# A change to a kernel

A Trainium2 kernel in raw Bass. Each change is traced through the code before it is run; then its result is given, and at the end why.

## The inputs

From the reference program:

~~~python
D_MODEL = 1024
BATCH = 1
SEQ = 512
DEPTH = 1
N_MIXERS = 2
N_ATTN_LAYERS = (DEPTH + N_MIXERS - 1) // N_MIXERS
N_FOURIER_LAYERS = DEPTH // N_MIXERS
N_DIFF_HEADS = 8
DIFF_HEAD_DIM = D_MODEL // N_DIFF_HEADS // 2
DIFF_V_DIM = 2 * DIFF_HEAD_DIM
Q_BLOCK = 128
N_FOURIER_GROUPS = 4
FOURIER_GROUP_DIM = D_MODEL // N_FOURIER_GROUPS
N_EXPERT_GROUPS = 4
EXPERTS_PER_GROUP = 4
N_EXPERTS = N_EXPERT_GROUPS * EXPERTS_PER_GROUP
EXPERT_TOP_K = 2
D_EXPERT = D_MODEL // 2
N_ADA = 6
ADA_INIT_SCALE = 0.5
EPS = 1e-6
DEPTH_2 = 2
N_ATTN_HEADS = 8
HEAD_DIM = D_MODEL // 16
ATTN_DIM = N_ATTN_HEADS * HEAD_DIM
FORGET_BIAS_MEAN = 3.0
POOL_WINDOWS = (2, 4, 8, 16)
N_POOL_GROUPS = len(POOL_WINDOWS)
POOL_GROUP_DIM = D_MODEL // 8
POOL_DIM = N_POOL_GROUPS * POOL_GROUP_DIM
EVEN_IN_DIM = 3 * ATTN_DIM + N_ATTN_HEADS + POOL_DIM
EVEN_MIX_DIM = ATTN_DIM + POOL_DIM
CONV_DIM = D_MODEL
CONV_WIDTH = 31
D_FF = 2816
FFN_CONV_WIDTH = 3
N_EVEN = (DEPTH_2 + 1) // 2
def setup_inputs(seed=0):
    out = dict(first_inputs(seed))
    for name, value in second_inputs(seed + 1).items():
        if name != "x":
            out[name + "_2"] = value
    return out
def setup_inputs(seed=0):
    import zlib
    import numpy as np
    out = dict(_drawn_inputs(seed))
    spreads = {}
    factors = {'norm_mix': 5.969,
     'norm_ffn': 4.306,
     'attn_lam_q1': 200.0,
     'attn_lam_k1': 53.16,
     'attn_lam_q2': 8.0,
     'attn_lam_k2': 8.0,
     'attn_subln': 6.316,
     'router_group_b': 8.0,
     'router_expert_b': 8.0,
     'even_q_norm_g_2': 6.118,
     'even_k_norm_g_2': 4.964,
     'odd_dw_b_2': 3.254,
     'odd_ln_b_2': 6.627,
     'ffn_conv_b_2': 3.172}
    for name, (base, spread) in spreads.items():
        noise = np.random.default_rng([zlib.crc32(name.encode()), seed]).standard_normal(out[name].shape)
        drawn = base * np.exp(spread * noise) if base else spread * noise
        out[name] = __import__('jax').numpy.asarray(drawn.astype(out[name].dtype))
    for name, factor in factors.items():
        out[name] = (out[name] * factor).astype(out[name].dtype)
    return out
~~~

## The kernel

This version passes the check below. Parts that the changes do not touch are left out, as marked.

~~~python
from contextlib import ExitStack
import concourse.bass as bass
from concourse import mybir
F32 = mybir.dt.float32
F32R = mybir.dt.float32r
I32 = mybir.dt.int32
U32 = mybir.dt.uint32
ALU = mybir.AluOpType
ACT = mybir.ActivationFunctionType
AX = mybir.AxisListType
P = 128
T = 512
NT = T // P
D = 1024
KC = D // P
H = 8
DH = 64
NE = 16
NG = 4
# ... lines 20 to 22 left out
FC = FF // P
WIN = (2, 4, 8, 16)
TAPS = 31
# ... lines 26 to 28 left out
PARTS_M = 6
AHEAD_M = 4
FIELDS = 5
# ... lines 32 to 40 left out
BIG = 1e30
# ... lines 42 to 52 left out
LAST_TAPS = TAPS - SHIFTS * LAST_SETS
# ... lines 54 to 82 left out
class Stream:
# ... lines 84 to 86 left out
        self.before = before
# ... lines 88 to 101 left out
    def split_lo(self, dve, i, c):
        s = c % SLOTS
        dve.wait_ge(self.hi_done, i * SLOTS + (c + 1))
        dve.tensor_tensor(self.lo[:, s, :], self.raw[:, s, :], self.hi[:, s, :].bitcast(F32),
                          ALU.subtract).then_inc(self.lo_done, 1)
# ... lines 107 to 113 left out
class ExpertStream:
# ... lines 115 to 124 left out
    def split_hi(self, act, base, lap, c):
        loaded, before = self.loaded[c % RING]
        act.wait_ge(loaded, lap * 16 + (before + 16 * (c // RING + 1)))
        act.wait_ge(self.used, base + (c + 1))
        act.activation(self.hi[c % PARTS_M], self.ring[:, c % RING], ACT.Copy).then_inc(self.hi_done, 1)
    def split_lo(self, dve, base, c):
        dve.wait_ge(self.hi_done, base + (c + 1))
        dve.tensor_tensor(self.lo[c % PARTS_M], self.ring[:, c % RING], self.hi[c % PARTS_M].bitcast(F32),
                          ALU.subtract).then_inc(self.lo_done, 1)
# ... lines 134 to 139 left out
def build(nc, a, out):
    ctx = ExitStack()
    with ctx:
        def sb(name, shape, dt=F32, stack=ctx):
            return stack.enter_context(nc.sbuf_tensor(name, shape, dt))
# ... lines 145 to 154 left out
        w_hi = sb("w_hi", [P, SLOTS, 1024], F32R)
        w_lo = sb("w_lo", [P, SLOTS, 1024], F32R)
# ... lines 157 to 163 stand in the diff
            pos_first = sb("pos_first", [P, P], stack=st)[:, 0:NT]
        sb("tmp_at", [P, 4, T])
# ... lines 166 to 171 left out
        at_p = tmp
        junk = sb("junk", [P, 2, P])
        std, rstd = junk[:, 0], junk[:, 1]
        w_r = sb("w_r", [P, KC, NG + NE])
        rounds = sb("rounds", [P, 1], I32)
        rounds_f = sb("rounds_f", [P, 4])
        iota_r = sb("iota_r", [P, P])
# ... lines 179 to 193 left out
        r4 = o_roots[:].rearrange("p a t h -> p (a t h)")[:, 0:12 * NT].rearrange("p (a t) -> p a t", t=NT)
# ... lines 195 to 244 left out
        with ExitStack() as st:
            with ExitStack() as st2:
                sb("h_tok_at", [P, KC * T], stack=st2)
                h_tok = sb("h_tok", [P, NT, D], stack=st2)
# ... lines 249 to 252 left out
            e_hi = sb("e_hi", [P, KC, P], F32R, stack=st)
            e_lo = sb("e_lo", [P, KC, P], F32R, stack=st)
# ... lines 255 to 263 left out
            onehot = sb("onehot", [P, 2, NT, P], F32R, stack=st)
            lg = sb("lg", [P, NT, NG + NE], stack=st)
            r44 = sb("r44", [P, 8, NT, 4], stack=st)
            r16 = sb("r16", [P, 3, NT, NE], stack=st)
            pos = sb("pos", [P, 2, NT], stack=st)
            gates = sb("gates", [P, 2, NT], stack=st)
            gate_parts = sb("gate_parts", [P, 2, 2 * NT], F32R, stack=st)
            numbers = sb("numbers", [P, 2, 2, NT], stack=st)
            slot_table = sb("slot_table", [P, NE, FIELDS], stack=st)
            slot_gate = sb("slot_gate", [P, NE], stack=st)
            slot_rows_f = sb("slot_rows_f", [P, 2, NE], stack=st)
            slot_rows = sb("slot_rows", [P, 2, NE], U32, stack=st)
            slot_late = sb("slot_late", [P, LATE * NT], stack=st)
# ... lines 277 to 283 stand in the diff
            r_tok = e_y0[:, 12 * (NG + NE):12 * (NG + NE) + NT]
            gain_diag = [(e_silu, e_hid)[k // 4][:, k % 4 * P:(k % 4 + 1) * P] for k in range(KC)]
            wr_part = e_y0[:, 0:KC * (NG + NE)].rearrange("p (k n) -> p k n", k=KC)
            wr_sum = e_y0[:, KC * (NG + NE):(KC + 1) * (NG + NE)]
        h_dram = nc.dram_tensor("h_dram", (T, D), F32, kind="Internal").ap()
        s_dram = nc.dram_tensor("s_dram", (1, D), F32, kind="Internal").ap()
# ... lines 290 to 296 stand in the diff
            return 0 if g >= CARRY else g % 2 * 2
# ... lines 298 to 301 left out
        def square_at(j):
            return tmp[:, j] if j < 4 else prod[:, j - 4]
        def sum_bank(n):
            return 2 if n == 4 else SSQ
        def head_step(g):
            return g // 8, g % 2, g % 8 // 2
        def turned_at(t):
            return (0, 2, 4, 0)[t]
# ... lines 310 to 316 left out
        def C(name, i=0, w=None):
            s = CONST[name]
            return const[:, s] if w is None else const[:, s.start + i:s.start + i + w]
# ... lines 320 to 329 left out
        in_const, in_x, in_x1, in_param, in_c = sems("in_const in_x in_x1 in_param in_c")
# ... lines 331 to 334 left out
        sm = ExpertStream(sem, a["w_m"], ring, [w_hi[:, s] for s in range(SLOTS)] + [m_hi[:, s] for s in range(PARTS_M - SLOTS)],
# ... lines 336 to 350 left out
        h_turned, h_tok_done, shift_done, h_stored, router_mm = sems("h_turned h_tok_done shift_done h_stored router_mm")
        wr_step, bias_mm, gain_diag_done, shift_in, std_split = sems("wr_step bias_mm gain_diag_done shift_in std_split")
# ... lines 353 to 358 stand in the diff
        y_evicted, scattered, y_free, y_added, y_turned = sems("y_evicted scattered y_free y_added y_turned")
        y_loaded = in_ada
        late_step, late_hi_done, late_lo_done = lam_step, std_split, route_sel
# ... lines 362 to 383 left out
        def shifted_rows(p, g, first, sets):
            n = SHIFTS * (sets - 1) + T
            rows = glu[32 * g:32 * (g + 1), p, first:first + n]
# ... lines 387 to 389 left out
        def _(sp):
# ... lines 391 to 439 left out
            n_rounds = sp.value_load(rounds[0:1, 0:1], min_val=1, max_val=NT)
# ... lines 441 to 498 left out
        def _(act):
# ... lines 500 to 533 left out
            def hi_parts(at, bias=None, after={}):
                for k in range(KC):
                    act.wait_ge(t_done, at + k + 1)
                    if bias is None:
                        ins = act.activation(h_hi[:, k], tmp[:, k % 4], ACT.Copy)
                    else:
                        ins = act.activation(h_hi[:, k], tmp[:, k % 4], ACT.Identity, bias=bias(k))
# ... lines 541 to 579 left out
            def evict_qk(c, bank):
                h, key = (c - KC) // 2, c % 2
# ... lines 582 to 647 left out
            def gain_diagonals():
                act.wait_ge(mod_done, KC + 1)
                for k in range(KC):
# ... lines 651 to 664 stand in the diff
                act.activation(h_tok[:, t].rearrange("p (b c) -> p b c", b=2), ps[:, turned_at(t):turned_at(t) + 2], ACT.Copy,
                               scale=r_tok[:, t:t + 1]).then_inc(h_tok_done, 1)
# ... lines 667 to 674 stand in the diff
                act.wait_ge(e_turned, n + 3)
                act.activation(e_hi[:].rearrange("p (b k) c -> p b (k c)", b=2), ps[:, 0:2], ACT.Copy).then_inc(e_hi_done, 1)
            def gate_silu(base, c, n):
                sm.multiplied(act, base, c)
                act.wait_ge(hid_done, n + 1)
                act.activation(e_silu[:], ps[:, 2], ACT.Silu).then_inc(silu_done, 1)
            def hidden_hi(n):
                act.wait_ge(hid_turned, n + 2)
                act.activation(hid_hi[:].rearrange("p f c -> p (f c)"), ps[:, 4], ACT.Copy).then_inc(hid_hi_done, 1)
            def evict_y(base, c, n, s):
                sm.multiplied(act, base, c)
                act.wait_ge(y_free, n + 1)
                act.activation(e_y[s][:].rearrange("p (b c) -> p b c", b=2), ps[:, 5:7], ACT.Copy).then_inc(y_evicted, 1)
# ... lines 688 to 701 left out
            with act.Fori(0, n_rounds) as r:
                base, lap = r * (12 * NE), r * NE
                for c in range(AHEAD_M):
# ... lines 705 to 713 stand in the diff
                        gate_silu(base, 3, r * NE)
                expert_tokens_hi(r * NE + 1)
# ... lines 716 to 721 left out
            act.wait_ge(y_evicted, n_rounds * NE + 1)
            for j in range(LATE):
                act.activation(late_hi[:, j], e_y[j][:], ACT.Copy).then_inc(late_hi_done, 1)
# ... lines 725 to 728 left out
            act.activation(std, rms_t[:, 0], ACT.Sqrt, bias=C("eps2"), scale=1.0 / D).then_inc(std_done, 1)
            act.activation(rms_t[:, 1], ps[:, SSQ, 0:P], ACT.Sqrt, bias=C("eps"), scale=1.0 / D).then_inc(std_done, 1)
            act.sem_inc(sq_done, KC)
            act.wait_ge(w2_in, 32)
            act.activation(wf_hi[:], w_f[:], ACT.Copy).then_inc(wf_hi_done, 1)
# ... lines 734 to 738 left out
            act.activation(negc[0:H], ps[0:H, 4], ACT.Copy).then_inc(f_copied, 1)
            sb_.multiplied(act, 0, SLOTS - 1)
            for t in range(NT):
                act.activation(v2[:, t], ps[:, t], ACT.Copy).then_inc(v2_done, 1)
# ... lines 743 to 833 left out
            def ffn_act(f, n, t_at, i0, c0):
                rms_std(n)
                sb_.split_hi(act, i0, c0 + AHEAD)
                def up(it, first):
                    for c in range(SLOTS):
# ... lines 839 to 843 left out
                        act.activation(tmp[:, c], ps[:, c], ACT.Identity,
                                       scale=PR_at("ffn_w", it, 6, 3 * p + (f * 2 + val) * 3 * FC + 2),
# ... lines 846 to 918 left out
        def _(pe):
# ... lines 920 to 1024 left out
            def values(g):
# ... lines 1026 to 1060 left out
            def turn_scaled(k, t):
                return pe.matmul(ps[:, turned_at(t) + k // 4, k % 4 * P:(k % 4 + 1) * P], x[:, k, t * P:(t + 1) * P],
                                 gain_diag[k], start=(k % 4 == 0), stop=False, skip_group_check=True)
# ... lines 1064 to 1102 left out
            for m in range(2, KC):
# ... lines 1104 to 1106 left out
                for k in range(KC):
# ... lines 1108 to 1112 left out
                    if m == 4 and k == 3:
                        pe.wait_ge(in_param, 48)
                        pe.wait_ge(wr_step, 4)
                        pe.wait_ge(gain_diag_done, KC)
# ... lines 1117 to 1126 left out
            pe.wait_ge(x_new, KC)
            logits(KC - 1)
# ... lines 1129 to 1150 stand in the diff
            pe.wait_ge(route_sel, 3)
            pe.matmul(ps[:, RB, 0:NT * NE], C("before"), r16[:, 0], start=True, stop=False, skip_group_check=True)
            for d in range(1, NT + 1):
# ... lines 1154 to 1160 stand in the diff
            def slots_of(made):
                pe.wait_ge(onehot_done, made)
                for b in range(2 * NT):
                    last = pe.matmul(ps[:, SSQ, 0:NE * FIELDS], onehot[:, b // NT, b % NT],
# ... lines 1165 to 1171 stand in the diff
                for k in range(KC):
                    last = pe.transpose(ps[:, k // 4, k % 4 * P:(k % 4 + 1) * P], e_x[s][:, k * P:(k + 1) * P], C("ident"))
# ... lines 1174 to 1189 stand in the diff
                        pe.wait_ge(e_lo_done, second_half)
                    sm.ready(pe, base, c0 + b)
                    for j in range(2):
                        hi, lo = sm.parts(c0 + b, j, FE)
                        k = 2 * b + j
                        pe.matmul(ps[:, bank], e_hi[:, k], hi, start=(k == 0), stop=False, skip_group_check=True)
                        pe.matmul(ps[:, bank], e_lo[:, k], hi, start=False, stop=False, skip_group_check=True)
                        last = pe.matmul(ps[:, bank], e_hi[:, k], lo, start=False, stop=(k == KC - 1), skip_group_check=True)
                    last.then_inc(sm.used, 1)
# ... lines 1199 to 1204 left out
            def expert_down(base, c0, n):
                pe.wait_ge(hid_lo_done, n + 2)
                pe.wait_ge(y_evicted, n + 1)
                for f in range(FEC):
# ... lines 1209 to 1215 left out
                    last.then_inc(sm.used, 1)
# ... lines 1217 to 1227 left out
            pe.sem_inc(sm.used, PARTS_M)
            pe.sem_inc(e_turned, 2)
            pe.sem_inc(hid_turned, 1)
            pe.wait_ge(rounds_done, 1)
            n_rounds = pe.value_load(rounds[0:1, 0:1], min_val=1, max_val=NT)
            with pe.Fori(0, n_rounds) as r:
                n = r * NE
                gather_first(r)
                pe.wait_ge(first_lo, r + 5)
                pe.wait_ge(silu_done, n + 1)
# ... lines 1238 to 1241 left out
                with pe.Fori(0, NE // 2 - 1) as m:
                    pe.wait_ge(e_lo_done, r * NE + m * 2 + 3)
                    expert_pe(r, m * 2 + 1, r * (NE // 2 - 1) + m, 1)
                    pe.wait_ge(e_lo_done, r * NE + m * 2 + 4)
                    expert_pe(r, m * 2 + 2, r * (NE // 2) + m + 1, 0)
                pe.wait_ge(e_lo_done, r * NE + (NE + 1))
                expert_pe(r, NE - 1, 0, 1)
# ... lines 1249 to 1255 stand in the diff
            pe.wait_ge(y_added, NT)
            for k in LAST_FIRST:
                for t in range(NT):
                    pe.matmul(ps[:, k, t * P:(t + 1) * P], y_tok[:, 0, t, k * P:(k + 1) * P], C("ident"), start=(t == 0),
# ... lines 1260 to 1573 left out
        def _(dve):
# ... lines 1575 to 1577 left out
            def normalise(h_at, gain, bias=None, after={}):
# ... lines 1579 to 1581 left out
                def lo(k):
# ... lines 1583 to 1585 left out
                    else:
                        ins = dve.scalar_tensor_tensor(out=h_lo[:, k], in0=tmp[:, k % 4], scalar=bias(k),
# ... lines 1588 to 1720 left out
            sa.split_lo(dve, 6, SLOTS - 1)
            dve.wait_ge(in_param, 48)
            dve.wait_ge(late_done, 2 * KC)
            dve.tensor_tensor(wr_part, w_r[:], mod[:, 3 * KC:4 * KC].unsqueeze(2).broadcast_to([P, KC, NG + NE]), ALU.mult)\
# ... lines 1725 to 1732 stand in the diff
                    if m < 7:
                        late_column(6 + LAM_STEPSS // 2 + n + (3 * m if m < 2 else 2 * m + 2))
# ... lines 1735 to 1737 left out
                if m == 2:
# ... lines 1739 to 1742 left out
                    dve.tensor_tensor(w_r[:], w_r[:], scale2[:].unsqueeze(2).broadcast_to([P, KC, NG + NE]), ALU.mult)\
                       .then_inc(wr_step, 1)
                sa.multiplied(dve, 6, m)
                dve.scalar_tensor_tensor(out=x[:, m], in0=ps[:, p_bank(m)], scalar=mod[:, 2 * KC + m:2 * KC + m + 1],
# ... lines 1747 to 1767 stand in the diff
                return tok_table[:, :, :, at:at + 2].rearrange("p b e f -> p f b e")
            def for_both(values):
                return values.unsqueeze(3).broadcast_to([P, 2, 2 * NT, NE])
            chosen_twice = chosen.unsqueeze(1).broadcast_to([P, 2, 2 * NT, NE])
            for n in range(3):
                link(dve.tensor_copy(numbers[:, n // 2, n % 2], C("tok")))
            link(dve.tensor_scalar(numbers[:, 1, 1], C("tok"), float(T), None, ALU.add))
# ... lines 1775 to 1780 stand in the diff
            dve.wait_ge(router_mm, 1)
# ... lines 1782 to 1804 stand in the diff
            link(dve.reciprocal(gates[:, 0], r4[:, 10]))
            link(dve.tensor_tensor(gates[:, 1], gates[:, 0], r4[:, 9], ALU.mult))
            gate = gates[:].rearrange("p n t -> p (n t)")
# ... lines 1808 to 1836 stand in the diff
                                  e_hi[:].bitcast(F32).rearrange("p (b k) c -> p b (k c)", b=2), ALU.subtract)\
                   .then_inc(e_lo_done, 1)
            def hidden_lo(n):
                dve.wait_ge(hid_hi_done, n + 1)
                dve.tensor_tensor(hid_lo[:].rearrange("p f c -> p (f c)"), ps[:, 4],
                                  hid_hi[:].bitcast(F32).rearrange("p f c -> p (f c)"), ALU.subtract).then_inc(hid_lo_done, 1)
            def hidden(base, c, n, e):
                dve.wait_ge(silu_done, n + 2)
# ... lines 1845 to 1862 left out
            dve.sem_inc(hid_done, 1)
            dve.sem_inc(hid_lo_done, 1)
            dve.sem_inc(e_lo_done, 1)
            dve.wait_ge(rounds_done, 1)
# ... lines 1867 to 1872 stand in the diff
                dve.wait_ge(slot_idx, r * 3 + 1)
                dve.scalar_tensor_tensor(out=slot_rows_f[:], in0=over(slot_table[:, :, 2], 1, [P, 2, NE]), scalar=-4096.0,
                                         in1=slot_table[:, :, 0:2].rearrange("p e f -> p f e"), op0=ALU.mult, op1=ALU.add)\
                   .then_inc(slot_idx, 1)
# ... lines 1877 to 1890 stand in the diff
                    sm.split_lo(dve, base, c)
# ... lines 1892 to 1897 left out
                dve.tensor_scalar(iota_r[:], iota_r[:], float(P), None, ALU.add).then_inc(iota_done, 1)
                dve.wait_ge(iota_done, r + 2)
                first_wanted()
                slots_wanted()
            dve.wait_ge(sm.lo_done, n_rounds * (12 * NE) + RING)
            dve.sem_inc(sb_.lo_done, SLOTS)
# ... lines 1904 to 1906 left out
            dve.wait_ge(y_loaded[NT - 1], 16 + 32)
# ... lines 1908 to 1914 stand in the diff
            for j in range(LATE):
                dve.wait_ge(late_hi_done, NT + j + 1)
                dve.tensor_tensor(late_lo[:, j], e_y[j][:], late_hi[:, j].bitcast(F32), ALU.subtract).then_inc(late_lo_done, 1)
            gain = over(PR("norm_final"), 2, [P, KC, 32])
            dve.tensor_tensor(gain_sq, gain, gain, ALU.mult)
            for n, k in enumerate(LAST_FIRST):
# ... lines 1921 to 1923 left out
            sb_.split_lo(dve, 0, 0)
            dve.tensor_tensor(gain_e[:], PR("norm_final"), PR("even_norm"), ALU.mult)
            dve.wait_ge(sq_free, 4 + KC * 4)
            dve.tensor_scalar(rms_t[:, 3], ps[:, SSQ, 0:P], C("eps"), None, ALU.mult).then_inc(rms_step, 1)
            dve.wait_ge(rms_step, 1)
            dve.tensor_tensor(rms_t[:, 0], ps[:, SSQ, P:2 * P], rms_t[:, 3], ALU.add).then_inc(rms_step, 1)
            dve.wait_ge(std_done, 3)
            dve.reciprocal(rstd, std).then_inc(rstd_done, 1)
# ... lines 1932 to 1934 left out
            dve.tensor_tensor(wf_lo[:], w_f[:], wf_hi[:].bitcast(F32), ALU.subtract).then_inc(wf_done, 1)
# ... lines 1936 to 1945 left out
            dve.tensor_copy(sel[0:H, 0], const[0:H, CONST["ident"].start:CONST["ident"].start + 1].broadcast_to([H, P]))\
# ... lines 1947 to 2155 left out
            def last_taps():
# ... lines 2157 to 2159 left out
                for n in range(LAST_TAPS):
                    j = TAPS - LAST_TAPS + n
                    src, w, acc = glu[:, p, j:j + T], PR("dw_w", q * TAPS + j, 1), fresh[n % 2]
                    if n >= 2:
                        dve.wait_ge(dve_tap, before + n - 1)
                        ins = dve.scalar_tensor_tensor(out=conv[:, q] if n == LAST_TAPS - 1 else acc, in0=src, scalar=w, in1=acc,
                                                       op0=ALU.mult, op1=ALU.add)
                    elif n:
                        ins = dve.tensor_scalar(acc, src, w, None, ALU.mult)
                    else:
                        ins = dve.tensor_scalar(acc, src, w, PR("dw_b", q, 1), ALU.mult, ALU.add)
# ... lines 2171 to 2222 left out
            for k in range(KC):
# ... lines 2224 to 2230 left out
                if k == 1:
                    dve.wait_ge(hhi_done, 5 * KC + NG + 1)
                    dve.tensor_tensor(c_lo[:, 0], act_out[:, 0], c_hi[:, 0].bitcast(F32), ALU.subtract).then_inc(hlo_done, 1)
# ... lines 2234 to 2237 left out
        def _(pool):
            def settle(slot):
                return pool.tensor_tensor(pool_carrier[:, slot:slot + 1], C("one"), C("one"), ALU.mult)
            def add_squares(n):
                total = squares_of(n)
                for j in range(1, SUMMED):
# ... lines 2244 to 2246 left out
                    pool.tensor_tensor(total, tmp[:, 0] if j == 1 else total, tmp[:, j % 4], ALU.add).then_inc(sq_free, 2 if j == 1 else 1)
            pool.wait_ge(ada_step, 2 * 6)
            pool.memset(o[:, NT - 1], 0.0).then_inc(zeroed, 1)
# ... lines 2250 to 2256 stand in the diff
            pool.wait_ge(h_tok_done, NT)
            pool.memset(e_y[0][:], 0.0).then_inc(zeroed, 1)
# ... lines 2259 to 2271 left out
            def scatter(r, e, s, copied):
                pool.tensor_copy(dst_e[:, s:s + 1], column(slot_dst, e)).then_inc(idx_ready, 1)
                pool.wait_ge(idx_ready, copied)
                pool.wait_ge(y_evicted, r * NE + e + 2)
# ... lines 2276 to 2278 left out
            def scatter_late(r):
                pool.wait_ge(idx_ready, r * COPIES + 1)
                pool.wait_ge(y_evicted, r * NE + 1)
# ... lines 2282 to 2434 left out
    for name, key in (("ada_b", "ada_b"), ("norm_mix", "norm_mix"), ("norm_ffn", "norm_ffn"),
                      ("norm_final", "norm_final"), ("subln", "attn_subln"), ("even_norm", "even_norm_g_2"),
                      ("pool_scale", "even_pool_scale_2"), ("odd_norm", "odd_norm_g_2"), ("dw_b", "odd_dw_b_2"),
                      ("ln_g", "odd_ln_g_2"), ("ln_b", "odd_ln_b_2"), ("ffn_norm", "ffn_norm_g_2"),
                      ("ffn_b", "ffn_conv_b_2")):
# ... lines 2440 to 2476 left out
~~~

## The check

Each version is built for the chip and then run in the instruction-level simulator with its race detector on. The run must end, and the outputs must be finite and agree with the reference within bounds. A version can fail by a data race, a semaphore race, a deadlock, NaN or inf, wrong values, a read of memory that it has not written, or a refusal by the build. The simulator fills memory that was never written with NaN and refuses most reads of bytes that still belong to an earlier tile.

## Change 1, to the kernel above

~~~diff
--- before.py
+++ after.py
@@ -157,7 +157,7 @@
         with ExitStack() as st:
             tmp = sb("tmp", [P, 4, T], stack=st)
         with ExitStack() as st:
-            sb("first_of_at", [P, T], stack=st)
+            std_parts = sb("std_parts", [P, NT, P], F32R, stack=st)
             first_of = sb("first_of", [P, NT, P], F32R, stack=st)
             tok_table = sb("tok_table", [P, 2 * NT, NE, FIELDS], F32R, stack=st)
             pos_of = sb("pos_of", [P, 2, NT, NE], stack=st)
@@ -277,7 +277,9 @@
             dst_late = sb("dst_late", [P, LATE], U32, stack=st)
             slot_src, slot_dst = slot_rows[:, 0], slot_rows[:, 1]
             shift_read, shift_rows = e_x[1], e_y[1]
-            std_of = tmp[:, 0].rearrange("p (t c) -> p t c", t=NT)
+            row_kind = slot_table[:, 0:2].rearrange("p e f -> p (e f)")
+            hi_rows, lo_rows, with_hi = row_kind[:, 4:6], row_kind[:, 6:8], row_kind[:, 8:10]
+            std_lo_row, shift_lo_row = lo_rows[:, 1:2], lo_rows[:, 0:1]
             token_at = slot_late[:, 0:LATE * NT].rearrange("p (e t) -> p e t", e=LATE)
             late_hi, late_lo = m_hi, m_lo
             router_c = e_y0[:, 10 * (NG + NE):11 * (NG + NE)]
@@ -290,7 +292,7 @@
         y_dram = nc.dram_tensor("y_dram", (2 * T + LATE, D), F32, kind="Internal").ap()
         c_dram = nc.dram_tensor("c_dram", (H, T), F32, kind="Internal").ap()
         ps = ctx.enter_context(nc.psum_tensor("ps", [P, 8, T], F32))
-        SSQ, RB = 7, 6
+        SSQ, RB, FIRST = 7, 6, 4
         def o_bank(h):
             return SSQ if h < 5 or h == H - 1 else h - 5
         def s_bank(g):
@@ -353,6 +355,8 @@
         route, route_sel, route_exp, rounds_done = sems("route route_sel route_exp rounds_done")
         onehot_done, slots_done, slot_idx, iota_done, idx_ready = sems("onehot_done slots_done slot_idx iota_done idx_ready")
         first_turned, first_hi, first_lo = lam_mm, bias_mm, wr_step
+        rows_known, std_hi_done, row_parts = route, shift_in, gain_diag_done
+        ROW_STEPS = 5
         e_turned, e_hi_done, e_lo_done = sems("e_turned e_hi_done e_lo_done")
         silu_done, hid_done, hid_turned, hid_hi_done, hid_lo_done = sems(
             "silu_done hid_done hid_turned hid_hi_done hid_lo_done")
@@ -651,14 +655,19 @@
                     act.activation(gain_diag[k], C("ident"), ACT.Copy, scale=scale2[:, k:k + 1]).then_inc(gain_diag_done, 1)
             def shift_by_chunks():
                 act.wait_ge(shift_in, 32)
-                act.activation(shift_rows[:].rearrange("q (k p) -> q k p", k=KC), shift_read[:].rearrange("q (p k) -> q k p", k=KC),
-                               ACT.Copy).then_inc(shift_done, 1)
+                act.wait_ge(rows_known, ROW_STEPS)
+                by_chunks = shift_read[:].rearrange("q (p k) -> q k p", k=KC)
+                act.activation(e_hi[:], by_chunks, ACT.Copy).then_inc(shift_done, 1)
+                act.activation(shift_rows[:].rearrange("q (k p) -> q k p", k=KC), by_chunks, ACT.Copy, scale=shift_lo_row)\
+                   .then_inc(shift_done, 1)
             split_and_square(sa, 6, 0, KC - AHEAD, 1, 0, 2, {3: gain_diagonals, 6: shift_by_chunks})
             rms_std(1)
             act.wait_ge(std_done, 2)
-            for t in range(NT):
-                act.activation(std_of[:, t], std, ACT.Copy, scale=C("pick", t * P, 1)).then_inc(std_split, 1)
+            act.activation(std_parts[:, 0], std, ACT.Copy).then_inc(std_hi_done, 1)
+            act.activation(rstd, std, ACT.Copy, scale=std_lo_row).then_inc(std_hi_done, 1)
             act.activation(scrap[:, 1:2], ones[:, 0:1], ACT.Exp)
+            act.sem_inc(silu_done, 1)
+            act.sem_inc(y_evicted, 1)
             act.wait_ge(rstd_done, 2)
             for t in range(NT):
                 act.wait_ge(h_turned, t + 1)
@@ -667,8 +676,6 @@
                 if t < 2:
                     act.wait_ge(route_sel, t + 1)
                     act.activation((r44[:, 1], r4[:, 9])[t], (r44[:, 0], r4[:, 8])[t], ACT.Exp).then_inc(route_exp, 1)
-            act.sem_inc(silu_done, 1)
-            act.sem_inc(y_evicted, 1)
             act.wait_ge(rounds_done, 1)
             n_rounds = act.value_load(rounds[0:1, 0:1], min_val=1, max_val=NT)
             def expert_tokens_hi(n):
@@ -705,9 +712,9 @@
                     sm.split_hi(act, base, lap, c)
                     if c == 1:
                         act.wait_ge(first_turned, r + 2)
-                        act.activation(e_hi[:, 0:KC // 2].rearrange("p k c -> p (k c)"), ps[:, 0], ACT.Copy).then_inc(first_hi, 1)
+                        act.activation(e_hi[:, 0:KC // 2].rearrange("p k c -> p (k c)"), ps[:, FIRST], ACT.Copy).then_inc(first_hi, 1)
                 act.wait_ge(e_turned, r * NE + 3)
-                act.activation(e_hi[:, KC // 2:].rearrange("p k c -> p (k c)"), ps[:, 1], ACT.Copy).then_inc(e_hi_done, 1)
+                act.activation(e_hi[:, KC // 2:].rearrange("p k c -> p (k c)"), ps[:, FIRST + 1], ACT.Copy).then_inc(e_hi_done, 1)
                 for c in range(8):
                     sm.split_hi(act, base, lap, c + AHEAD_M)
                     if c == 5:
@@ -1129,22 +1136,23 @@
             rms_sum(1, KC - 1)
             for t in range(2):
                 turn_scaled(KC - 1, t)
-            for k in range(KC // 2):
-                turn_scaled(k, 2)
             pe.wait_ge(std_done, 2)
             pe.matmul(ps[:, SSQ, R_AT:R_AT + NT], std, C("pick").rearrange("p (t c) -> p t c", t=NT)[:, :, 0], start=True,
                       stop=True, skip_group_check=True).then_inc(rb_done, 1)
-            for k in range(KC // 2, KC):
+            for k in range(KC // 2):
                 turn_scaled(k, 2)
-            pe.wait_ge(shift_done, 1)
+            pe.wait_ge(row_parts, KC + 2)
             def add_shift(t):
-                pe.wait_ge(std_split, t + 1)
+                rows = slice(32 * t, 32 * (t + 1))
                 for b in range(2):
-                    last = pe.matmul(ps[:, turned_at(t) + b], std_of[:, t], shift_rows[:, b * T:(b + 1) * T], start=False,
+                    last = pe.matmul(ps[:, turned_at(t) + b], std_parts[rows, 1], e_lo[rows, b * NT:(b + 1) * NT], start=False,
                                      stop=True, skip_group_check=True)
                 last.then_inc(h_turned, 1)
             add_shift(0)
             add_shift(1)
+            for k in range(KC // 2, KC):
+                turn_scaled(k, 2)
+            add_shift(2)
             pe.wait_ge(h_tok_done, 1)
             for k in range(KC // 2):
                 turn_scaled(k, 3)
@@ -1154,7 +1162,6 @@
                 last = pe.matmul(ps[:, RB, d * NE:(NT + 1) * NE], ones[:], r16[:, 0, 0:NT + 1 - d], start=False,
                                  stop=(d == NT), skip_group_check=True)
             last.then_inc(router_mm, 1)
-            add_shift(2)
             for k in range(KC // 2, KC):
                 turn_scaled(k, 3)
             add_shift(3)
@@ -1165,7 +1172,6 @@
                                      tok_table[:, b].rearrange("p e f -> p (e f)"), start=(b == 0), stop=(b == 2 * NT - 1),
                                      skip_group_check=True)
                 last.then_inc(slots_done, 1)
-            slots_of(2)
             def turn_tokens(pair, n, s):
                 pe.wait_ge(fetched[s], pair * 16 + 16)
                 pe.wait_ge(e_lo_done, n + 1)
@@ -1174,16 +1180,19 @@
                 last.then_inc(e_turned, 1)
             def gather_first(r):
                 n = r * NE
-                pe.wait_ge(h_tok_done, NT)
-                pe.wait_ge(onehot_done, r * 3 + 3)
-                pe.wait_ge(e_lo_done, n + 1)
+                pe.wait_ge(onehot_done, r * 3 + 1)
+                pe.wait_ge(y_evicted, n + 1)
                 for b in range(2):
                     for t in range(NT):
+                        if b == 0:
+                            pe.wait_ge(h_tok_done, t + 1)
                         for j in range(KC // 2):
                             k = b * (KC // 2) + j
-                            last = pe.matmul(ps[:, b, j * P:(j + 1) * P], h_tok[:, t, k * P:(k + 1) * P], first_of[:, t].bitcast(F32),
+                            last = pe.matmul(ps[:, FIRST + b, j * P:(j + 1) * P], h_tok[:, t, k * P:(k + 1) * P], first_of[:, t].bitcast(F32),
                                              start=(t == 0 and j == 0), stop=(t == NT - 1), skip_group_check=True)
                     last.then_inc(e_turned if b else first_turned, 1)
+                    if b == 0:
+                        slots_of(r * 3 + 3)
             def expert_in(base, c0, bank, second_half=None):
                 for b in range(4):
                     if b == 2 and second_half is not None:
@@ -1249,7 +1258,6 @@
                 turn_hidden(r * NE + (NE - 1))
                 unread(2)
                 expert_down(r * (12 * NE), 12 * NE - 4, r * NE + (NE - 1))
-                slots_of(r * 3 + 6)
             pe.wait_ge(sm.used, n_rounds * (12 * NE) + PARTS_M)
             pe.sem_inc(sb_.used, SLOTS)
             pe.wait_ge(y_evicted, n_rounds * NE + 1)
@@ -1725,8 +1733,28 @@
                .then_inc(wr_step, 1)
             dve.wait_ge(wr_step, 1)
             dve.tensor_reduce(out=wr_sum, in_=wr_part.rearrange("p k n -> p n k"), axis=AX.X, op=ALU.add).then_inc(wr_step, 1)
+            steps = [0]
+            def step(ins):
+                steps[0] += 1
+                ins.then_inc(route, 1)
+                return steps[0]
+            def link(ins):
+                dve.wait_ge(route, step(ins))
+            dve.wait_ge(in_const, 16)
+            link(dve.tensor_reduce(out=row_kind[:, 0:4], in_=C("ident").rearrange("p (t c) -> p c t", t=NT)[:, 0:4], axis=AX.X,
+                                   op=ALU.add))
+            link(dve.tensor_tensor(hi_rows, row_kind[:, 1:3], row_kind[:, 0:1].broadcast_to([P, 2]), ALU.add))
+            link(dve.tensor_tensor(lo_rows, row_kind[:, 1:3], row_kind[:, 3:4].broadcast_to([P, 2]), ALU.add))
+            link(dve.tensor_tensor(with_hi[:, 0:1], hi_rows[:, 0:1], std_lo_row, ALU.subtract))
+            link(dve.tensor_tensor(with_hi[:, 1:2], hi_rows[:, 1:2], shift_lo_row, ALU.subtract))
             for m in range(KC):
                 c = m + AHEAD
+                if m == KC - 1:
+                    dve.wait_ge(shift_done, 2)
+                    dve.wait_ge(gain_diag_done, KC)
+                    dve.scalar_tensor_tensor(out=e_lo[:].rearrange("p k c -> p (k c)"),
+                                             in0=e_hi[:].bitcast(F32).rearrange("p k c -> p (k c)"), scalar=with_hi[:, 1:2],
+                                             in1=shift_rows[:], op0=ALU.mult, op1=ALU.add).then_inc(row_parts, 1)
                 if SLOTS <= c < 2 * SLOTS:
                     sa.split_lo(dve, 6, c)
                 for n in range(3 if m < 2 else 2):
@@ -1747,21 +1775,10 @@
                                          in1=x[:, m], op0=ALU.mult, op1=ALU.add).then_inc(x_new, 1)
             dve.sem_inc(sm.lo_done, RING)
             dve.sem_inc(t_done, KC)
-            steps = [0]
-            def link(ins):
-                steps[0] += 1
-                ins.then_inc(route, 1)
-                dve.wait_ge(route, steps[0])
             def over(ap, axis, shape):
                 return ap.unsqueeze(axis).broadcast_to(shape)
             T4, G4 = [P, NT, 4], [P, NT, NG, 4]
             pri = over(C("pri"), 1, T4)
-            def first_max(values, top, key, key_max, onehot_out):
-                link(dve.tensor_reduce(out=top, in_=values, axis=AX.X, op=ALU.max))
-                link(dve.tensor_tensor(key, values, over(top, 2, T4), ALU.is_equal))
-                link(dve.tensor_tensor(key, key, pri, ALU.mult))
-                link(dve.tensor_reduce(out=key_max, in_=key, axis=AX.X, op=ALU.max))
-                link(dve.tensor_tensor(onehot_out, key, over(key_max, 2, T4), ALU.is_equal))
             TN, TE = [P, NT, NG + NE], [P, NT, NE]
             chosen = r16[:, 1:3].rearrange("p n t e -> p (n t) e")
             def fields(at):
@@ -1775,6 +1792,9 @@
             for j in range(LATE):
                 link(dve.tensor_scalar(dst_late[:, j:j + 1], C("tok")[:, 0:1], FAR, float(2 * T + j), ALU.mult, ALU.add))
             dve.tensor_scalar(iota_r[:], C("iota"), 1.0, None, ALU.add).then_inc(iota_done, 1)
+            dve.wait_ge(std_hi_done, 32 + 2)
+            dve.scalar_tensor_tensor(out=std_parts[:, 1], in0=std_parts[:, 0].bitcast(F32), scalar=with_hi[:, 0:1], in1=rstd,
+                                     op0=ALU.mult, op1=ALU.add).then_inc(row_parts, 1)
             dve.wait_ge(rb_done, 2)
             dve.reciprocal(r_tok, ps[:, SSQ, R_AT:R_AT + NT]).then_inc(rstd_done, 1)
             dve.wait_ge(rstd_done, 2)
@@ -1782,23 +1802,81 @@
             link(dve.tensor_tensor(lg[:], ps[:, RB, 0:NT * (NG + NE)].rearrange("p (t n) -> p t n", t=NT), over(r_tok, 2, TN),
                                    ALU.mult))
             link(dve.tensor_tensor(lg[:], lg[:], over(router_c, 1, TN), ALU.add))
-            group, choice1, choice2 = r44[:, 3], r44[:, 6], r44[:, 7]
-            first_max(lg[:, :, 0:NG], r4[:, 0], r44[:, 2], r4[:, 1], group)
-            dve.tensor_tensor(r44[:, 0], lg[:, :, 0:NG], over(r4[:, 0], 2, T4), ALU.subtract).then_inc(route_sel, 1)
-            link(dve.tensor_tensor(r16[:, 0].rearrange("p t (g e) -> p t g e", g=NG),
-                                   lg[:, :, NG:].rearrange("p t (g e) -> p t g e", g=NG), over(group, 3, G4), ALU.mult))
-            link(dve.tensor_reduce(out=r44[:, 4], in_=r16[:, 0].rearrange("p t (g e) -> p t e g", g=NG), axis=AX.X,
-                                   op=ALU.add))
-            first_max(r44[:, 4], r4[:, 4], r44[:, 2], r4[:, 5], choice1)
-            link(dve.scalar_tensor_tensor(out=r44[:, 5], in0=choice1, scalar=-BIG, in1=r44[:, 4], op0=ALU.mult, op1=ALU.add))
-            first_max(r44[:, 5], r4[:, 6], r44[:, 2], r4[:, 7], choice2)
-            dve.tensor_tensor(r4[:, 8], r4[:, 6], r4[:, 4], ALU.subtract).then_inc(route_sel, 1)
-            for n, choice in ((1, choice1), (2, choice2)):
-                link(dve.tensor_tensor(r16[:, n].rearrange("p t (g e) -> p t g e", g=NG), over(group, 3, G4),
-                                       over(choice, 2, G4), ALU.mult))
+            def by_group(values):
+                return values.rearrange("p t (g e) -> p t g e", g=NG)
+            def by_four(values):
+                return values.rearrange("p t (g e) -> p (t g) e", g=NG)
+            def each(values):
+                return over(values.rearrange("p t g -> p (t g)"), 2, [P, NT * NG, 4])
+            group, group_top, group_key, group_max = r44[:, 3], r4[:, 0], r44[:, 2], r4[:, 1]
+            tops, tops2, key_max = r44[:, 4], r44[:, 6], r44[:, 5]
+            key, choice1, choice2 = r16[:, 0], r16[:, 1], r16[:, 2]
+            rest = pos_of[:, 0]
+            pri_all = over(C("pri"), 1, [P, NT * NG, 4])
+            all_lg, group_lg = by_group(lg[:, :, NG:]), lg[:, :, 0:NG]
+            dve.tensor_reduce(out=tops, in_=all_lg, axis=AX.X, op=ALU.max).then_inc(route, 1)
+            step_a = steps[0] + 1
+            steps[0] = step_a
+            step_g = step(dve.tensor_reduce(out=group_top, in_=group_lg, axis=AX.X, op=ALU.max))
+            dve.wait_ge(route, step_a)
+            step_a = step(dve.tensor_tensor(by_group(key), all_lg, over(tops, 3, G4), ALU.is_equal))
+            dve.wait_ge(route, step_g)
+            step_g = step(dve.tensor_tensor(group_key, group_lg, over(group_top, 2, T4), ALU.is_equal))
+            dve.wait_ge(route, step_a)
+            step_a = step(dve.tensor_tensor(by_four(key), by_four(key), pri_all, ALU.mult))
+            dve.wait_ge(route, step_g)
+            step_g = step(dve.tensor_tensor(group_key, group_key, pri, ALU.mult))
+            dve.wait_ge(route, step_a)
+            step_a = step(dve.tensor_reduce(out=key_max, in_=by_group(key), axis=AX.X, op=ALU.max))
+            dve.wait_ge(route, step_g)
+            step_g = step(dve.tensor_reduce(out=group_max, in_=group_key, axis=AX.X, op=ALU.max))
+            dve.wait_ge(route, step_a)
+            step_a = step(dve.tensor_tensor(by_four(choice1), by_four(key), each(key_max), ALU.is_equal))
+            dve.wait_ge(route, step_g)
+            step_g = step(dve.tensor_tensor(group, group_key, over(group_max, 2, T4), ALU.is_equal))
+            dve.wait_ge(route, step_a)
+            step_a = step(dve.scalar_tensor_tensor(out=by_group(rest), in0=by_group(choice1), scalar=-BIG, in1=all_lg, op0=ALU.mult,
+                                                   op1=ALU.add))
+            dve.tensor_tensor(r44[:, 0], group_lg, over(group_top, 2, T4), ALU.subtract).then_inc(route_sel, 1)
+            dve.wait_ge(route, step_a)
+            step_a = step(dve.tensor_reduce(out=tops2, in_=by_group(rest), axis=AX.X, op=ALU.max))
+            step_g = step(dve.tensor_tensor(by_group(choice1), by_group(choice1), over(group, 3, G4), ALU.mult))
+            dve.wait_ge(route, step_a)
+            step_a = step(dve.tensor_tensor(by_four(key), by_four(rest), each(tops2), ALU.is_equal))
+            step_g = step(dve.tensor_tensor(r44[:, 7], tops2, tops, ALU.subtract))
+            dve.wait_ge(route, step_a)
+            step_a = step(dve.tensor_tensor(by_four(key), by_four(key), pri_all, ALU.mult))
+            dve.wait_ge(route, step_g)
+            step_g = step(dve.tensor_tensor(r44[:, 7], r44[:, 7], group, ALU.mult))
+            dve.wait_ge(route, step_a)
+            step_a = step(dve.tensor_reduce(out=key_max, in_=by_group(key), axis=AX.X, op=ALU.max))
+            dve.wait_ge(route, step_g)
+            dve.tensor_reduce(out=r4[:, 8], in_=r44[:, 7], axis=AX.X, op=ALU.add).then_inc(route_sel, 1)
+            dve.wait_ge(route, step_a)
+            link(dve.tensor_tensor(by_four(choice2), by_four(key), each(key_max), ALU.is_equal))
+            link(dve.tensor_tensor(by_group(choice2), by_group(choice2), over(group, 3, G4), ALU.mult))
             dve.tensor_tensor(r16[:, 0], r16[:, 1], r16[:, 2], ALU.add).then_inc(route_sel, 1)
-            link(dve.tensor_tensor(fields(0), chosen_twice, for_both(numbers[:].rearrange("p f n t -> p f (n t)")), ALU.mult))
-            link(dve.tensor_copy(tok_table[:, :, :, 2], chosen))
+            step(dve.tensor_tensor(fields(0), chosen_twice, for_both(numbers[:].rearrange("p f n t -> p f (n t)")), ALU.mult))
+            step(dve.tensor_copy(tok_table[:, :, :, 2], chosen))
+            dve.wait_ge(router_mm, 2)
+            step_a = step(dve.tensor_reduce(out=rounds_f[:, 0:1], in_=ps[:, RB, NT * NE:(NT + 1) * NE], axis=AX.X, op=ALU.max))
+            step_g = step(dve.scalar_tensor_tensor(out=pos_first, in0=ps[:, RB, 0:NT * NE].rearrange("p (t e) -> p t e", t=NT)[:, :, 0],
+                                                   scalar=1.0, in1=r16[:, 0, :, 0], op0=ALU.add, op1=ALU.mult))
+            dve.wait_ge(route, step_a)
+            link(dve.tensor_scalar(rounds_f[:, 1:2], rounds_f[:, 0:1], float(P), 1.0, ALU.is_gt, ALU.add))
+            for n in (2, 3):
+                link(dve.scalar_tensor_tensor(out=rounds_f[:, n:n + 1], in0=rounds_f[:, 0:1], scalar=float(n * P),
+                                              in1=rounds_f[:, n - 1:n], op0=ALU.is_gt, op1=ALU.add))
+            dve.tensor_copy(rounds[:], rounds_f[:, 3:4]).then_inc(rounds_done, 1)
+            def slots_wanted():
+                for n in range(2):
+                    dve.tensor_tensor(onehot[:, n], over(pos[:, n], 2, [P, NT, P]), over(iota_r[:], 1, [P, NT, P]),
+                                      ALU.is_equal).then_inc(onehot_done, 1)
+            def first_wanted():
+                dve.tensor_tensor(first_of[:], over(pos_first, 2, [P, NT, P]), over(iota_r[:], 1, [P, NT, P]),
+                                  ALU.is_equal).then_inc(onehot_done, 1)
+            dve.wait_ge(iota_done, 1)
+            first_wanted()
             dve.wait_ge(route_exp, 2)
             link(dve.tensor_reduce(out=r4[:, 2], in_=r44[:, 1], axis=AX.X, op=ALU.add))
             link(dve.scalar_tensor_tensor(out=r4[:, 10], in0=r4[:, 9], scalar=1.0, in1=r4[:, 2], op0=ALU.add, op1=ALU.mult))
@@ -1808,29 +1886,12 @@
             link(dve.tensor_copy(gate_parts[:, 0], gate))
             link(dve.tensor_tensor(gate_parts[:, 1], gate, gate_parts[:, 0].bitcast(F32), ALU.subtract))
             link(dve.tensor_tensor(fields(3), chosen_twice, for_both(gate_parts[:].bitcast(F32)), ALU.mult))
-            dve.wait_ge(router_mm, 2)
             link(dve.scalar_tensor_tensor(out=pos_of[:].rearrange("p n t e -> p n (t e)"),
                                           in0=ps[:, RB, 0:NT * NE].unsqueeze(1).broadcast_to([P, 2, NT * NE]), scalar=1.0,
                                           in1=r16[:, 1:3].rearrange("p n t e -> p n (t e)"), op0=ALU.add, op1=ALU.mult))
             link(dve.tensor_reduce(out=pos[:].rearrange("p n t -> p (n t)"), in_=pos_of[:].rearrange("p n t e -> p (n t) e"),
                                    axis=AX.X, op=ALU.add))
-            link(dve.tensor_tensor(pos_first, pos_of[:, 0, :, 0], pos_of[:, 1, :, 0], ALU.add))
-            def slots_wanted():
-                for n in range(2):
-                    dve.tensor_tensor(onehot[:, n], over(pos[:, n], 2, [P, NT, P]), over(iota_r[:], 1, [P, NT, P]),
-                                      ALU.is_equal).then_inc(onehot_done, 1)
-            def first_wanted():
-                dve.tensor_tensor(first_of[:], over(pos_first, 2, [P, NT, P]), over(iota_r[:], 1, [P, NT, P]),
-                                  ALU.is_equal).then_inc(onehot_done, 1)
-            dve.wait_ge(iota_done, 1)
             slots_wanted()
-            link(dve.tensor_reduce(out=rounds_f[:, 0:1], in_=ps[:, RB, NT * NE:(NT + 1) * NE], axis=AX.X, op=ALU.max))
-            link(dve.tensor_scalar(rounds_f[:, 1:2], rounds_f[:, 0:1], float(P), 1.0, ALU.is_gt, ALU.add))
-            for n in (2, 3):
-                link(dve.scalar_tensor_tensor(out=rounds_f[:, n:n + 1], in0=rounds_f[:, 0:1], scalar=float(n * P),
-                                              in1=rounds_f[:, n - 1:n], op0=ALU.is_gt, op1=ALU.add))
-            dve.tensor_copy(rounds[:], rounds_f[:, 3:4]).then_inc(rounds_done, 1)
-            first_wanted()
             def expert_tokens_lo(n):
                 dve.wait_ge(e_hi_done, n + 1)
                 dve.tensor_tensor(e_lo[:].rearrange("p (b k) c -> p b (k c)", b=2), ps[:, 0:2],
@@ -1867,6 +1928,10 @@
             n_rounds = dve.value_load(rounds[0:1, 0:1], min_val=1, max_val=NT)
             with dve.Fori(0, n_rounds) as r:
                 base = r * (12 * NE)
+                sm.split_lo(dve, base, 0)
+                dve.wait_ge(first_hi, r + 2)
+                dve.tensor_tensor(e_lo[:, 0:KC // 2].rearrange("p k c -> p (k c)"), ps[:, FIRST],
+                                  e_hi[:, 0:KC // 2].bitcast(F32).rearrange("p k c -> p (k c)"), ALU.subtract).then_inc(first_lo, 1)
                 dve.wait_ge(slots_done, r + 1)
                 dve.wait_ge(idx_ready, r * COPIES + 1)
                 dve.tensor_copy(slot_table[:].rearrange("p e f -> p (e f)"), ps[:, SSQ, 0:NE * FIELDS]).then_inc(slot_idx, 1)
@@ -1877,14 +1942,10 @@
                 dve.wait_ge(slot_idx, r * 3 + 2)
                 dve.tensor_scalar(slot_rows[:], slot_rows_f[:], 4096.0, None, ALU.add).then_inc(slot_idx, 1)
                 dve.tensor_tensor(slot_gate[:], slot_table[:, :, 3], slot_table[:, :, 4], ALU.add)
-                sm.split_lo(dve, base, 0)
                 sm.split_lo(dve, base, 1)
-                dve.wait_ge(first_hi, r + 2)
-                dve.tensor_tensor(e_lo[:, 0:KC // 2].rearrange("p k c -> p (k c)"), ps[:, 0],
-                                  e_hi[:, 0:KC // 2].bitcast(F32).rearrange("p k c -> p (k c)"), ALU.subtract).then_inc(first_lo, 1)
                 sm.split_lo(dve, base, 2)
                 dve.wait_ge(e_hi_done, r * NE + 1)
-                dve.tensor_tensor(e_lo[:, KC // 2:].rearrange("p k c -> p (k c)"), ps[:, 1],
+                dve.tensor_tensor(e_lo[:, KC // 2:].rearrange("p k c -> p (k c)"), ps[:, FIRST + 1],
                                   e_hi[:, KC // 2:].bitcast(F32).rearrange("p k c -> p (k c)"), ALU.subtract).then_inc(e_lo_done, 1)
                 sm.split_lo(dve, base, 3)
                 for c in range(4, 8 + AHEAD_M):
@@ -1908,7 +1969,7 @@
             dve.wait_ge(y_added, NT - 1)
             dve.tensor_tensor(y_tok[:, 0, NT - 1], y_tok[:, 0, NT - 1], y_tok[:, 1, NT - 1], ALU.add).then_inc(y_added, 1)
             dve.wait_ge(late_step, 5 + NT)
-            dve.wait_ge(slots_done, n_rounds + 1)
+            dve.wait_ge(slots_done, n_rounds)
             for j in range(LATE):
                 dve.tensor_tensor(onehot[:, j], over(token_at[:, j], 2, [P, NT, P]), over(C("iota"), 1, [P, NT, P]),
                                   ALU.is_equal).then_inc(late_lo_done, 1)
@@ -2250,7 +2311,7 @@
             pool.sem_inc(idx_ready, 1)
             pool.wait_ge(x_new, 1)
             pool.memset(e_x[0][:], 0.0).then_inc(zeroed, 1)
-            pool.wait_ge(shift_done, 1)
+            pool.wait_ge(shift_done, 2)
             pool.memset(e_x[1][:], 0.0).then_inc(zeroed, 1)
             pool.wait_ge(rounds_done, 1)
             n_rounds = pool.value_load(rounds[0:1, 0:1], min_val=1, max_val=NT)
~~~

### Trace

1. The diff, in order.
- SBUF: `first_of_at` [P, T] becomes `std_parts` [P, 4, 128] F32R, also 2048 bytes. `row_kind` is the first 10 columns of `slot_table`. `std_of` goes.
- PSUM: `FIRST` = 4 moves the first gather from banks 0 and 1 to 4 and 5.
- Semaphores: `rows_known` = `route`, `std_hi_done` = `shift_in`, `row_parts` = `gain_diag_done`.
- ACT: `shift_by_chunks` writes `e_hi` and `shift_rows` and counts 2. The four `std_of` writes with `.then_inc(std_split, 1)` become two writes on `std_hi_done`. The increments of `silu_done` and `y_evicted` move earlier.
- PE: `add_shift` uses 32 rows, `add_shift(2)` moves up, `gather_first` waits per tile, and `slots_of` moves into it.
- DVE: row masks, `e_lo` and `std_parts[:, 1]`, two interleaved routing chains, rounds and `first_of` earlier, `first_lo` earlier, and the late wait becomes `slots_done, n_rounds`.
- Pool: waits for `shift_done` 2.

2. Row masks. The identity viewed as (t=4, c=32) and summed over t gives k_c = 1 where p % 32 == c, for c = 0..3. Then `hi_rows` = (k0+k1, k0+k2), and `lo_rows` = (k1+k3, k2+k3). So `std_lo_row` = k2+k3, `shift_lo_row` = k1+k3, and `with_hi` = (k0+k1-k2-k3, k0+k2-k1-k3). `std_parts[:, 1]` holds hi, hi, lo, lo in rows 0 to 3 of each 32. `e_lo` holds hi, lo, hi, lo. The 32-row product is the sum of all four partial products, and rows 4 to 31 give zero. This needs std and the shift in rows 32t to 32t+3. The lines that fill them are left out, though ACT reads all 128 rows of both.

3. `add_shift` shapes: the stationary is [32, 128], the moving operand is 4 x 128 = 512 columns, and both are F32R. The starts 0, 32, 64 and 96 are legal row tiles. Output is one bank per matmul. Calls 0, 1, 2 write banks 0-1, 2-3 and 4-5, so consecutive row tiles use different banks.

4. Does `row_kind` survive? `slot_table` is rewritten only after `slots_done`. ACT's reads of the masks are finished at `shift_done` 2 and `std_hi_done` 34, both waited for by DVE earlier. Closed.

5. `row_parts`: ACT brings `gain_diag_done` to 8. DVE runs `dve.wait_ge(gain_diag_done, KC)` before its 9th increment, so PE's earlier wait for 8 meets only ACT's. PE then waits for 10. Closed. `shift_in`: the DMAs give 32, ACT adds 33 and 34 in order, and `dve.wait_ge(std_hi_done, 32 + 2)` needs all of them. Closed.

6. `route`: only DVE counts on it. The first five are links, so ACT's wait for 5 has one meaning. In the interleaved chains with base N, the `tops` reduce is N+1 and `group_top` is N+2. The equality test on `tops` waits for N+1 and the group test for N+2. In the later pair, `tops2` is followed by the masking of `choice1`, and `rest` already has its copy of the unmasked `choice1`. The final add into `r16[:, 0]` follows a link on `choice2`, which comes after the masking. Closed.

7. Do the routing values agree? Choosing the top two in every group and then masking by the chosen group selects the same experts. `r4[:, 8]` becomes the sum over groups of (tops2 - tops) x group, which is the same difference. Closed.

8. `gather_first`, r = 0. PE waits for `onehot_done` 1, `y_evicted` 1, and at b=0, t=0 for `h_tok_done` 1, then writes bank 4. ACT's eviction of tile 2 reads `ps[:, 4:6]` and is signalled by `h_tok_done` 3. Does anything order them? `y_evicted` 1 now comes from a `sem_inc` ahead of the evictions. `onehot_done` 1 comes from `first_wanted()`, which precedes `dve.wait_ge(route_exp, 2)`. `rounds_done` comes from DVE too. No printed wait closes the pair. The old `h_tok_done, NT` did. In time, ACT evicts tile 2 soon after `route_sel` 2, while PE still has `router_mm`, the rounds steps and `first_of` ahead of it, so the overlap is possible rather than certain. The Trainium skill's "PSUM — Partial Sum Buffer" makes a TensorE write against a ScalarE read of one bank and quadrant an error if they coincide.

9. `slots_of`: each trip now calls it once with r*3+3, so the total is `n_rounds`. The late wait was changed to `n_rounds` accordingly. Per trip, DVE adds three to `onehot_done`: `first_wanted` then `slots_wanted`, which matches r*3+1 and r*3+3. Closed.

10. `first_lo`: `wr_step` has 4 before the loop, and PE waits for r+5. DVE now waits for `first_hi` r+2 ahead of `slots_done` r+1. PE's b=0 pass increments `first_turned` before `slots_of`, and ACT answers `first_hi` without any slot result. PE then reaches `slots_of`, whose one-hots were made before. No cycle.

11. The removed block: which waits went with `std_split`? PE's `pe.wait_ge(std_split, t + 1)` is gone with it. But the name has an alias: `late_step, late_hi_done, late_lo_done = lam_step, std_split, route_sel`. At the tail, DVE still executes `dve.wait_ge(late_hi_done, NT + j + 1)`, that is 5 for j = 0 and 6 for j = 1. The NT in it was the four increments of the deleted loop over t.

12. What raises it now? ACT's `act.activation(late_hi[:, j], e_y[j][:], ACT.Copy).then_inc(late_hi_done, 1)` runs LATE times. LATE's value is left out, but `onehot[:, j]` has two entries and is indexed by j over LATE, so LATE is at most 2. The count ends at 2 at most. Could an unseen line supply the missing four? In the version before, the four old increments made the first late copy the 5th. Another four, present in both versions, would have let the wait for 5 pass before any late copy, so the passing code leaves no room for them. DVE stops at 5 > 2. `late_lo` is never made, and the final stages on DVE behind this wait never run.

13. Does `late_lo_done` = `route_sel` keep its base? It still gets exactly three increments: `r44[:, 0]`, `r4[:, 8]`, `r16[:, 0]`. Its base is unchanged, so only `late_hi_done` lost its base.

14. Weighing. The bank 4 pair of step 8 comes earlier in the program, but it depends on schedule and on how strictly the detector counts a wait for 1. The starved `late_hi_done` holds on every schedule: DVE wants 5 and at most 2 arrive. The forecast is a hang at the late tokens, with a data race on bank 4 as the main alternative.

Verdict before the run: it deadlocks (chance of passing: 3 in 100).

### Result

The version failed with a data race.

~~~text
PsumBankConflict: PSUM bank conflict (core 0): PE WRITE(ps) and the earlier Activation READ(ps) both use PSUM bank 4, partitions 0-31, and nothing orders them: the earlier instruction is Activation instruction #252 and engine PE is only synchronized with Activation instructions through #248.
Prior Instruction I-1202 : ACT Activation wait:S[h_turned]>=3 out=[dt.float32@h_tok_set+2048:[[4096, 128], [1, 1024]]] in=[dt.float32@ps_set+2048:[[4096, 128], [1, 1024]], 0, dt.float32@e_y0_set+242:[[1024, 128], [1, 1]], 0] func=ActivationFunctionType.Copy  update:S[h_tok_done]++1
Current Instruction I-4550 :  PE Matmult wait:S[h_tok_done]>=1 out=[dt.float32@ps_set+2048:[[4096, 128], [1, 128]]] in=[dt.float32@first_of_set:[[512, 128], [1, 128]], dt.float32@h_tok_set:[[4096, 128], [1, 128]]] start_tensor_calc=True stop_tensor_calc=False tile_size=(128, 128) tile_position=(0, 0) 
~~~

## Trying a fix

Step 8 of the trace found this pair: Activation #252 is tile 2's eviction (`h_turned` 3), while PE instruction I-4550 waits only for `h_tok_done` 1. The first gather needs 3 before bank 4. Step 11's lost base of NT on `late_hi_done` also needs repair; restoring it at the source keeps every wait's number.

~~~diff
--- before.py
+++ after.py
@@ -666,4 +666,5 @@
             act.activation(std_parts[:, 0], std, ACT.Copy).then_inc(std_hi_done, 1)
             act.activation(rstd, std, ACT.Copy, scale=std_lo_row).then_inc(std_hi_done, 1)
+            act.sem_inc(late_hi_done, NT)
             act.activation(scrap[:, 1:2], ones[:, 0:1], ACT.Exp)
             act.sem_inc(silu_done, 1)
@@ -1186,5 +1187,5 @@
                     for t in range(NT):
                         if b == 0:
-                            pe.wait_ge(h_tok_done, t + 1)
+                            pe.wait_ge(h_tok_done, max(t + 1, NT - 1))
                         for j in range(KC // 2):
                             k = b * (KC // 2) + j
~~~

Tile 2's read of banks 4 and 5 is complete before PE's first gather write, and tile 3 is still awaited only at t = 3. ACT's evictions need nothing from that gather, so no cycle forms. The `sem_inc` restores 4, making the late copies 5 and later as before, without a new semaphore or space. The main risk is another conflict in the reordered rounds, or an unseen use of a shared semaphore. Chance of passing: 73 in 100.

The patched version passed the check.

The pass confirms that both hunks together end the run with right values. Neither hunk was tested alone, and the patched version was not run on a chip. The wait is a real ordering and cures the bank 4 fault. It gives up part of the per-tile overlap: the products of tiles 0 and 1 now also wait for tile 2's eviction. The `sem_inc` puts back the lost base of four.

## Why change 1 failed

The deciding rule is bank ownership: the Trainium skill's "PSUM — Partial Sum Buffer" asks for a semaphore guard per bank and quadrant between engines. Before the change the first gather wrote banks 0 and 1 behind `h_tok_done, NT`.

The second fault has its own rule: a threshold on a shared semaphore includes the increments of its other name.

On a chip, that page makes a coincident access an error with wrong read data, and a write landing first would destroy tile 2. How often timing would allow either is not run.

The trace in hindsight. Step 14 went wrong. It put the starved `late_hi_done` first because it "holds on every schedule", and it called the bank 4 pair dependent on schedule. Step 8 had already shown that no printed wait closes the pair. Its words "the overlap is possible rather than certain" speak of time alone. The detector asks whether waits order the two accesses, not whether they come close in time, so the report was to be expected, and `gather_first` runs long before the late tokens.

Steps 11 and 12 stand on the code. With only the race cured, the hang would be expected next; that version was not run. The patched version has neither fault.

Step 3 compared only successive `add_shift` calls. It did not compare each 32-row matmul with the full-height `turn_scaled` into the same bank, which the patched version keeps. A simulator pass does not settle that on a chip.

To carry over. When a PSUM target moves to other banks and a full-count wait is split per tile, find the last reader of each new bank and compare the count it signals with the first wait before the write. Rank an unordered pair by where it stands in the program, since the checker tests ordering and not overlap in time.
